# A change to a kernel

A Trainium2 kernel in raw Bass. Each change is traced through the code before it is run; then its result is given, and at the end why.

## The inputs

From the reference program:

~~~python
D_MODEL = 1024
BATCH = 1
SEQ = 256
DEPTH = 1
N_MEM = 256
SB_HEADS = 8
SB_HEAD_DIM = 64
SB_WIDTH = SB_HEADS * SB_HEAD_DIM
ML_HEADS = 4
ML_HEAD_DIM = 128
ML_WIDTH = ML_HEADS * ML_HEAD_DIM
ML_CONV = 4
ML_CHUNK = 128
XA_HEADS = 4
XA_HEAD_DIM = 128
XA_WIDTH = XA_HEADS * XA_HEAD_DIM
N_BRANCH = 3
D_FF = 2816
FF_CONV = 3
Q_BLOCK = 128
EPS = 1e-6
IN_SIZES = (SB_WIDTH, SB_WIDTH, SB_WIDTH, ML_WIDTH, ML_WIDTH, ML_WIDTH, ML_WIDTH,
            ML_HEADS, ML_HEADS, XA_WIDTH, N_BRANCH * D_MODEL)
IN_TOTAL = sum(IN_SIZES)
DEPTH_2 = 2
MEM_LEN = 256
HG_HEADS = 8
HG_KDIM = 128
HG_VDIM = 128
HG_QK_W = HG_HEADS * HG_KDIM
HG_WIDTH = HG_HEADS * HG_VDIM
HG_CHUNK = 64
MLA_HEADS = 8
MLA_NOPE = 64
MLA_ROPE = 32
MLA_VDIM = 64
MLA_WIDTH = MLA_HEADS * MLA_VDIM
MLA_Q_RANK = 256
MLA_KV_RANK = 128
ROPE_THETA = 10000.0
MEM_HEADS = 4
MEM_HDIM = 128
MEM_WIDTH = MEM_HEADS * MEM_HDIM
MIX_WIDTH = HG_WIDTH + MLA_WIDTH + MEM_WIDTH
IN_WIDTH = sum(IN_SIZES_2)
RMS_EPS = 1e-6
def setup_inputs(seed=0):
    out = dict(first_inputs(seed))
    for name, value in second_inputs(seed + 1).items():
        if name != "x":
            out[name + "_2"] = value
    return out
def setup_inputs(seed=0):
    import zlib
    import numpy as np
    out = dict(_drawn_inputs(seed))
    spreads = {}
    factors = {'g_mix': 3.499,
     'ml_conv_b': 8.0,
     'ml_b_i': 64.0,
     'ml_g_out': 8.0,
     'g_mem': 8.0,
     'xa_g_q': 8.0,
     'xa_g_k': 8.0,
     'g_ffn': 3.784,
     'ff_conv_b': 7.596,
     'mem_2': 6.149,
     'hgrn_lb_logits_2': 4.042,
     'hgrn_out_norm_2': 8.0,
     'mla_q_norm_2': 8.0,
     'mla_kv_norm_2': 8.0,
     'w_mla_uq_2': 4.52,
     'w_mla_uk_2': 5.019,
     'w_mla_uv_2': 2.892,
     'w_mem_k_2': 6.875,
     'w_mem_v_2': 5.94}
    for name, (base, spread) in spreads.items():
        noise = np.random.default_rng([zlib.crc32(name.encode()), seed]).standard_normal(out[name].shape)
        drawn = base * np.exp(spread * noise) if base else spread * noise
        out[name] = __import__('jax').numpy.asarray(drawn.astype(out[name].dtype))
    for name, factor in factors.items():
        out[name] = (out[name] * factor).astype(out[name].dtype)
    return out
~~~

## The kernel

This version passes the check below. Parts that the changes do not touch are left out, as marked.

~~~python
import contextlib
import math
import numpy as np
import concourse.bass as bass
from concourse import mybir
F32 = mybir.dt.float32
F32R = mybir.dt.float32r
U32 = mybir.dt.uint32
I32 = mybir.dt.int32
ALU = mybir.AluOpType
ACT = mybir.ActivationFunctionType
AX = mybir.AxisListType
P = 128
SEQ, DM = 256, 1024
NB = SEQ // P
KT = DM // P
EPS, LN_EPS, NEG = 1e-6, 1e-5, -1e30
LAYERS = 2
ALPHA = (2 * LAYERS) ** 0.25
SB_H, SB_D = 8, 64
ML_H, ML_D = 4, 128
XA_H, XA_D = 4, 128
D_FF = 2816
FT = D_FF // P
HG_H, HG_D = 8, 128
MLA_H, NOPE, ROPE = 8, 64, 32
QK_D = NOPE + ROPE
Q_RANK, KV_RANK = 256, 128
TRI = P + P + P
HALVES = (64, 32, 16, 8, 4, 2, 1)
SMALL = HALVES[2:]
def constants():
    i, j = np.arange(P)[:, None], np.arange(P)[None, :]
    upto = (i <= j).astype(np.float32)
    every = np.ones((P, P), np.float32)
    none = np.zeros((P, P), np.float32)
    inv = 1.0 / (np.float32(10000.0) ** (np.arange(0, ROPE, 2, dtype=np.float32) / np.float32(ROPE)))
# ... lines 38 to 51 stand in the diff
        "eights": 8.0 * every,
        "strict": np.concatenate([(i < j).astype(np.float32), every, (i < j).astype(np.float32)], 1),
        "causal": np.concatenate([upto, every, upto], 1),
        "pick": pick.reshape(P, -1),
    }
    at, n = {}, 0
    for name, a in parts.items():
        at[name] = (n, n + a.shape[1])
        n += a.shape[1]
    table = np.concatenate([np.asarray(a, np.float32) for a in parts.values()], 1)
    return np.ascontiguousarray(table), at
CONST, CONST_AT = constants()
TURN_PARTS = (6.28125, 0.0019350051879882812, 3.019916050561733e-07)
PI = 3.1415925
def by_column(*rows):
    return np.concatenate([v.reshape(-1, P).T for v in rows], 1)
PARAM_NAMES = {"block1": ("g_mix", "g_mem", "g_ffn", "ml_conv_w", "ml_conv_b"), "ffn": ("ff_conv_w", "ff_conv_b"),
               "heads": ("xa_g_q", "xa_g_k", "hgrn_out_norm_2", "mla_q_norm_2", "mla_kv_norm_2"), "logits": ("hgrn_lb_logits_2",)}
PARAMS = {"block1": 0, "ffn": 8 * KT, "heads": 8 * KT + 8 * FT, "logits": 8 * KT + 8 * FT + 10,
          "bias": 10 * KT + 8 * FT + 10, "end": 10 * KT + 8 * FT + 18}
def laid_out(inputs):
    named = {name: np.asarray(inputs[name]) for name in _INS}
    arrays = {name: np.ascontiguousarray(named[name]) for name in _WHOLE}
    bias = np.concatenate([named["ml_b_i"][0], named["ml_b_f"][0]])
    columns = [by_column(*(named[name] for name in names)) for names in PARAM_NAMES.values()]
    arrays["params"] = np.ascontiguousarray(np.concatenate([*columns, np.broadcast_to(bias, (P, 2 * ML_H))], 1))
    for name in ("mem", "mem_2"):
        arrays[name] = np.ascontiguousarray(named[name][0].T.reshape(KT, P, SEQ).transpose(1, 0, 2))
    arrays["positions"] = np.ascontiguousarray(named["positions_2"][0].reshape(NB, P).T)
# ... lines 81 to 86 left out
def wide(w, col, n=512, row=0, rows=DM):
    return [piece(w, r, 2, col, n) for r in range(row, row + rows, 2 * P)]
def block1_groups(a):
# ... lines 90 to 97 left out
    groups = [("xak", [piece(kv, k * P, 1, 0, 512) for k in range(2)] + wide(kv, 0, row=2 * P, rows=DM - 2 * P)), ("xav", wide(kv, 512))]
    groups += [(n, wide(w, o[n])) for n in ("xaq", "sbq", "sbk", "sbv", "mlq", "mlk", "mlv", "mlo")]
    groups.append(("if", [piece(w, 0, KT, o["if"], 8)]))
    for br, w_out in ((0, a["w_sb_out"][0]), (2, a["w_xa_out"][0]), (1, a["w_ml_out"][0])):
        for c in range(2):
            groups.append((f"gate{br}{c}", wide(w, o["gate"] + br * DM + c * 512)))
        for c in range(2):
            groups.append((f"out{br}{c}", wide(w_out, c * 512, rows=512)))
    groups.append(("memk", wide(a["w_mem_k_2"][0], 0)))
    groups += [(f"o{c}", wide(a["w_o"][0], c * 512)) for c in range(2)]
    groups.append(("memv", wide(a["w_mem_v_2"][0], 0)))
    up = a["w_up"][0]
    for c in range(FT // 2):
        groups.append((f"up{c}", [[(up[r:r + 2 * P, v:v + 256].rearrange("(k p) c -> p k c", p=P), 2, 256, s)
                                   for s, v in ((0, c * 256), (256, D_FF + c * 256))] for r in range(0, DM, 2 * P)]))
    for c in range(2):
        groups.append((f"down{c}", wide(a["w_down"][0], c * 512, rows=D_FF)))
    return groups
def layer_groups(a, L):
# ... lines 117 to 127 left out
    groups += [(f"memout{c}", wide(out, c * 512, row=1536, rows=512)) for c in range(2)]
# ... lines 129 to 132 left out
    groups += [(f"heads{c}", wide(out, c * 512, row=1024, rows=512) + wide(out, c * 512)) for c in range(2)]
# ... lines 134 to 140 left out
class Signals:
    def __init__(self, new):
# ... lines 143 to 246 left out
        self.hg_ca = new("hg_ca")
# ... lines 248 to 251 left out
        self.hg_zero = new("hg_zero")
        self.hg_pr = new("hg_pr")
        self.hg_cp = new("hg_cp")
# ... lines 255 to 274 left out
LEVEL_BANK = {8: 3, 7: 3, 6: 3, 5: 3, 4: 2, 3: 1, 2: 3}
GROWS = 7
def stack_kernel(nc, a, out):
    groups = [((None, name), ps) for name, ps in block1_groups(a)]
    for L in range(LAYERS):
# ... lines 280 to 283 left out
    for key, ps in groups:
# ... lines 285 to 287 left out
        elif key[1] == "memq":
            runs = [((key[0], name), b, b + 2) for b in (0, 2) for name in ("memq", "memg")]
        elif key[1] in ("heads1", "memg"):
            runs = []
        for to, b, e in runs:
            for n in range(b, e):
                number[to].append(len(pieces))
                pieces.append(shape[to][n])
    dims = [piece_dims(loads) for loads in pieces]
    loaded, per_slot = [], [0] * SLOTS
    for c, loads in enumerate(pieces):
        per_slot[c % SLOTS] += 16 * len(loads)
        loaded.append(per_slot[c % SLOTS])
    ctx = contextlib.ExitStack()
    with ctx:
        def sb(name, dims, dt=F32):
            return ctx.enter_context(nc.sbuf_tensor(name, dims, dt))
        raw = [sb(f"raw{i}", [P, 1024]) for i in range(SLOTS)]
        whi = [sb(f"whi{i}", [P, 1024], F32R) for i in range(SPLIT)]
        wlo = [sb(f"wlo{i}", [P, 1024], F32R) for i in range(SPLIT)]
        act_hi = sb("act_hi", [P, KT, SEQ], F32R)
        act_lo = sb("act_lo", [P, KT, SEQ], F32R)
        with nc.sbuf_tensor("under_y", [P, 2, FT, SEQ], F32) as under_y:
            pass
        y_hi = sb("y_hi", [P, FT, SEQ], F32R)
        y_lo = sb("y_lo", [P, FT, SEQ], F32R)
        X = sb("X", [P, NB, DM])
        const = sb("const", [P, CONST.shape[1]])
        par = sb("par", [P, PARAMS["end"]])
        lb = sb("lb", [P, 2, KT])
        cur = sb("cur", [P, 4 + 2 * KT])
        gout = sb("gout", [P, ML_H * ML_D])
        trig = sb("trig", [P, 2, NB, ROPE // 2])
        stat = sb("stat", [P, 256])
        epsb = sb("epsb", [P, 2])
# ... lines 323 to 329 stand in the diff
        def cst(name):
            b, e = CONST_AT[name]
            return const[:, b:e]
        cols1 = par[:, PARAMS["block1"]:PARAMS["ffn"]].rearrange("p (v k) -> p v k", k=KT)
        cols2 = par[:, PARAMS["ffn"]:PARAMS["heads"]].rearrange("p (v k) -> p v k", k=2 * FT)
        cols3 = par[:, PARAMS["heads"]:PARAMS["logits"]]
        logits = par[:, PARAMS["logits"]:PARAMS["bias"]].rearrange("p (v k) -> p v k", k=KT)
        rowbias = par[:, PARAMS["bias"]:PARAMS["end"]]
# ... lines 338 to 344 stand in the diff
                return v.rearrange("p (a b) -> p a b", b=dims[1])
            if len(dims) == 3:
                return v.rearrange("p (a b c) -> p a b c", b=dims[1], c=dims[2])
            return v
        ONE4 = stat[:, 244:248]
        def spread(v, n):
            return v.unsqueeze(len(v.shape)).to_broadcast([*v.shape, n])
        def over(v, n):
            return v.unsqueeze(1).to_broadcast([v.shape[0], n, *v.shape[1:]])
        def f32(v):
            return v.bitcast(F32)
        s = Signals(lambda name: ctx.enter_context(nc.semaphore(name)))
        w_loaded = [ctx.enter_context(nc.semaphore(f"w_loaded{i}")) for i in range(SLOTS)]
        evac = [ctx.enter_context(nc.semaphore(f"evacuated{i}")) for i in range(2)]
        def links(eng, sem):
            count = [0]
            def link(ins):
                count[0] += 1
                ins.then_inc(sem, 1)
                eng.wait_ge(sem, count[0])
            return link
        def done(name, L):
            return s.w_used, number[L, name][-1] + 1
# ... lines 368 to 370 left out
        def bank(name, L=None):
            return proj[place[L, name] % 2][:, :, :]
        def tiles(name, L=None):
# ... lines 374 to 380 left out
        MEM, MEM_SQ = ar(14336, KT, SEQ), ar(4096, KT, SEQ)
        MEM_SUM = MEM_SQ[:, 0, :]
        IDLE = ar(9216, SEQ)
        XN = ar(6144, NB, DM)
        QK, QKV = ar(0, 16, P), ar(2048, NB, 512)
        QK_SQ, QKT, XP, XPT = ar(3072, 16, P), ar(5120, 8, SEQ), ar(3072, 8, SEQ), ar(7168, 8, SEQ)
        SBQK, SBV = ar(9216, 8, SEQ), ar(11264, NB, 512)
        SBA, SBB = ar(0, 4, TRI), ar(1536, 4, TRI)
        PRE, CV = ar(12288, 8, SEQ), ar(14336, 8, SEQ)
        MLV = ar(4096, NB, ML_H, ML_D + 1)
        MLO = ar(5136, NB, ML_H, ML_D)
        MLD, MLW = ar(0, 4, TRI), ar(1536, 4, TRI)
        MLH, MLSQ = ar(3072, 8, P), ar(6160, 8, P)
        MLY = ar(7184, NB, ML_H, ML_D)
        ROWS = [ar(8208 + 256 * n, SEQ) for n in range(4)]
        GATE, MERGED, GTMP = ar(9232, NB, DM), ar(11280, NB, DM), ar(0, NB, 512)
        FU = [ar(n * 1024, 4, SEQ) for n in range(2)]
        FG = [ar(2048 + n * 512, 2, SEQ) for n in range(2)]
        MEM2_AT = {None: ar(14336, KT, SEQ), 0: ar(12288, KT, SEQ)}
        CK = ar(0, NB, Q_RANK + KV_RANK + ROPE)
        MQT, MGT, MKT, MV = ar(4096, 4, SEQ), ar(1024, 4, SEQ), ar(10240, 4, SEQ), ar(11264, NB, 512)
        MP, MPT = ar(6144, 8, SEQ), ar(8192, 8, SEQ)
        LQ, LK = ar(1024, NB, MLA_H, QK_D), ar(2560, NB, MLA_H, QK_D)
        LV, LGT = ar(4096, NB, 512), ar(5120, 4, SEQ)
        LQT, LKT = ar(6144, 8, SEQ), ar(8192, 8, SEQ)
        ROT = [ar(6144 + n * 256, NB, MLA_H, ROPE // 2) for n in range(4)]
        CSQ = ar(7168, 4, 256)
        LS = ar(10240, 4, TRI)
# ... lines 409 to 418 stand in the diff
        MEM_hi, MEM_lo = y_hi[:, 14:22, :], y_lo[:, 14:22, :]
        def sides(half, four):
            k, q, g = HKT[:, 4 * four, :], HQP[:, 4 * four, :], TOTAL[half]
            if half < 64:
                n, step, side = 4 * SEQ // (2 * half), 2 * half, q.offset + half - k.offset
                at, g_step, g_side = 4 * four * SEQ // half + 1, 2, -1
            else:
                n, step, side = 4, SEQ, q.offset + SEQ - half - k.offset
                at, g_step, g_side = 16 * four + 1, 4, 1
            z, across = [[step, n], [side, 2], [1, half]], [[g_step, n], [g_side, 2], [0, half]]
            if half == 1:
                z, across = [z[1], z[0]], [across[1], across[0]]
            return (bass.AP(tensor=k.tensor, offset=k.offset, ap=[k.ap[0], *z]),
                    bass.AP(tensor=g.tensor, offset=g.offset + at, ap=[g.ap[0], *across]))
        LATENT = mix[:, 0:3, :].rearrange("p n c -> p (n c)").rearrange("p (h t) -> p h t", t=TRI)
        def pair_of(v, p):
            return v[:, 2 * p:2 * p + 2, :]
        def both(v, heads, n):
            return bass.AP(tensor=v.tensor, offset=v.offset, ap=[v.ap[0], [TRI, heads], [SEQ, 2], [1, n]])
        block = ctx.enter_context(nc.Block())
        @block.sync
        def _(sp):
            for c, loads in enumerate(pieces):
# ... lines 442 to 450 left out
                    sp.wait_ge(s.w_lo, c - SLOTS + 1)
                k, n = dims[c]
                view = raw[c % SLOTS][:, 0:k * n].rearrange("p (k c) -> p k c", c=n)
                for src, _, cols, shift in loads:
                    sp.dma_start(view[:, :, shift:shift + cols], src).then_inc(w_loaded[c % SLOTS], 16)
            sp.wait_ge(s.ln_x, 4 * LAYERS - 2)
            sp.dma_start(out[0, 0:P], X[:, 0, :]).then_inc(s.out_done, 16)
            for c in range(2):
                cols = slice(c * 512, (c + 1) * 512)
                sp.wait_ge(s.ln_x, 4 * LAYERS - 1 + c)
                sp.dma_start(out[0, P:SEQ, cols], X[:, 1, cols]).then_inc(s.out_done, 16)
            sp.wait_ge(s.out_done, 48)
        @block.gpsimd
        def _(pool):
            pool.wait_ge(s.w_lo, 4 * SLOTS)
            pool.dma_start(gout[:, :], a["ml_g_out"].rearrange("l h d -> l (h d)").to_broadcast([P, 512])).then_inc(s.rows_in, 16)
            pool.dma_start(posi[:, :], a["positions"]).then_inc(s.rows_in, 16)
            mem2 = a["mem_2"]
            pool.wait_ge(s.ml_s, 1)
            pool.dma_start(MEM2_AT[None], mem2).then_inc(s.mem2_in, 16)
            for L in range(LAYERS):
                if L + 1 < LAYERS:
# ... lines 473 to 479 stand in the diff
                    pool.wait_ge(s.hg_f, 2)
                    pool.wait_ge(s.hg_z, 16 * L)
                for n, half in enumerate(HALVES[-2::-1]):
                    if n:
                        pool.wait_ge(s.hg_g, 6 * L + n)
                    parts = TOTAL[half // 2].rearrange("p (n s) -> p n s", s=2)
                    nc.gpsimd.tensor_tensor(TOTAL[half], parts[:, :, 0], parts[:, :, 1], ALU.mult).then_inc(s.hg_g, 1)
                pool.wait_ge(s.hg_o, 4 * L + 4)
                pool.dma_start(LNG[:, :], a["ln_g_2"][L:L + 1, :].to_broadcast([P, DM])).then_inc(s.ln_in, 16)
                pool.dma_start(LNB[:, :], a["ln_b_2"][L:L + 1, :].to_broadcast([P, DM])).then_inc(s.ln_in, 16)
        @block.tensor
        def _(pe):
            mm = nc.tensor.matmul
            def project(name, L, hi, lo, tile0=0, ready=None, part=None, half=None):
                g, ps, at = place[L, name], shape[L, name], number[L, name]
                begin_at, end_at = part or (0, len(ps))
                if g >= 2 and begin_at == 0:
                    pe.wait_ge(evac[g % 2], g // 2)
                o_feature, o_token = tiles(name, L), bank(name, L)
                total = sum(piece_dims(loads)[0] for loads in ps)
                seen = sum(piece_dims(loads)[0] for loads in ps[:begin_at])
                k0 = tile0 + seen
                for n in range(begin_at, end_at):
# ... lines 503 to 511 left out
                    if name.rstrip("0123456789") in FEATURE_MAJOR:
                        rows = min(cols, P)
                        for j in range(cols // rows):
                            o = o_feature[0:rows, j, :]
                            for i in range(k):
                                begin, end = seen + i == 0, seen + i == total - 1
                                wc = slice(j * rows, (j + 1) * rows)
# ... lines 519 to 521 left out
                    else:
                        for b in range(NB):
                            o = o_token[:, b, 0:cols]
                            tb = slice(b * P, (b + 1) * P)
                            for i in range(k):
                                begin, end = seen + i == 0, seen + i == total - 1
# ... lines 528 to 530 left out
                            if half is not None and n == len(ps) - 1 and b == 0:
                                last.then_inc(half, 1)
# ... lines 533 to 535 left out
            def project_by_block(name, L, hi, lo, tile0, begin_at, half):
                ps, at, o_token = shape[L, name], number[L, name], bank(name, L)
                for b in range(NB):
                    tb = slice(b * P, (b + 1) * P)
                    k0 = tile0 + sum(piece_dims(loads)[0] for loads in ps[:begin_at])
                    for n in range(begin_at, len(ps)):
# ... lines 542 to 553 left out
                        elif n == len(ps) - 1:
                            last.then_inc(half, 1)
# ... lines 556 to 581 left out
            def values(V, W, heads):
                for hh, h in enumerate(heads):
                    o = mix[64 * (h % 2):64 * (h % 2) + 64, 0, (hh // 2) * SEQ:(hh // 2 + 1) * SEQ]
                    mm(o, V[:, 0, h * 64:(h + 1) * 64], W[:, hh, 0:SEQ], start=True, stop=False)
                    last = mm(o[:, P:SEQ], V[:, 1, h * 64:(h + 1) * 64], W[:, hh, SEQ:TRI], start=False, stop=True)
# ... lines 587 to 617 left out
            for grp, more in enumerate((("mlq", "mlk"), ("mlv", "mlo"))):
# ... lines 619 to 623 left out
                for hh in range(4):
                    h = 4 * grp + hh
                    rows = slice(64 * (h % 2), 64 * (h % 2) + 64)
                    q, k = SBQK[rows, h // 2, :], SBQK[rows, 4 + h // 2, :]
                    mm(mix[:, hh, 0:SEQ], k[:, 0:P], q, start=True, stop=False, skip_group_check=True)
                    last = mm(mix[:, hh, SEQ:TRI], k[:, P:SEQ], q[:, P:SEQ], start=False, stop=False, skip_group_check=True)
# ... lines 630 to 633 left out
                for hh in range(4):
                    mm(mix[:, hh, 0:SEQ], cst("suffix"), SBB[:, hh, 0:SEQ], start=False, stop=False, skip_group_check=True)
                    mm(mix[:, hh, P:SEQ], cst("eights"), SBB[:, hh, SEQ:TRI], start=False, stop=False, skip_group_check=True)
                    last = mm(mix[:, hh, SEQ:TRI], cst("suffix"), SBB[:, hh, SEQ:TRI], start=False, stop=True, skip_group_check=True)
# ... lines 638 to 672 left out
            for h in range(ML_H):
                mm(mix[:, h, 0:SEQ], CV[:, 4 + h, 0:P], CV[:, h, :], start=True, stop=True)
                last = mm(mix[:, h, SEQ:TRI], CV[:, 4 + h, P:SEQ], CV[:, h, P:SEQ], start=True, stop=True)
# ... lines 676 to 679 left out
            for h in range(ML_H):
                for b in range(NB):
                    o = mix[:, h, b * SEQ:b * SEQ + ML_D + 1]
                    last = mm(o, MLW[:, h, b * P:(b + 1) * P], MLV[:, 0, h, :], start=True, stop=b == 0)
                    if b:
                        last = mm(o, MLW[:, h, SEQ:TRI], MLV[:, 1, h, :], start=False, stop=True)
# ... lines 686 to 713 left out
            def layer(L):
# ... lines 715 to 717 left out
                if L == 0:
                    pe.wait_ge(*out_of("down0", None))
                    turn(KT // 2, lambda k, b: X[:, b, k * P:(k + 1) * P], 0)
                    project("down1", None, y_hi, y_lo, part=(5, 11), half=s.tok_half)
# ... lines 722 to 765 left out
                def scores(grp):
                    for hh in range(4):
# ... lines 768 to 770 left out
                        for cols in ((slice(0, P), slice(P, SEQ)) if hh == 2 else (slice(0, SEQ),)):
# ... lines 772 to 776 left out
                        for c in range(3):
                            last = nc.tensor.transpose(LATENT[:, hh, c * P:(c + 1) * P], LS[:, hh, c * P:(c + 1) * P], ident)
                    last.then_inc(s.mla_pt, 1)
                def products(l):
                    at = LEVELS.index(l)
                    for four in range(2):
                        if l == 8:
                            if L:
                                pe.wait_ge(s.hg_x, 4 * four + 4)
                            else:
                                pe.wait_ge(*out_of(f"hgf{four}", L))
                            pe.wait_ge(*out_of(f"hgq{four}", L))
                        else:
                            pe.wait_ge(s.hg_z, 16 * L + 2 * (at - 1) + four + 1)
                        if l in (7, 6, 5):
                            pe.wait_ge(s.hg_cp, 6 * L + 8 - l)
                        elif l == 2:
                            pe.wait_ge(s.hg_cp, 6 * L + 4)
                        elif l == 1:
                            pe.wait_ge(s.mla_g, 2 * L + 2)
                            pe.wait_ge(s.hg_cp, 6 * L + 6)
                        elif l == 0:
                            pe.wait_ge(s.hg_cp, 6 * L + 5)
# ... lines 800 to 810 stand in the diff
                                        t, at_col = b * P + 64 * n, 64 * h + 32 * b
                                        last = mm(mix[64 * n:64 * n + 32, LEVEL_BANK[l], at_col:at_col + 32], zk[:, t:t + 32], zq[:, t + 32:t + 64], start=True, stop=True)
                            elif l == 1:
                                for b in range(NB):
                                    for j in range(2):
                                        t, at_col = b * P + 32 * j, 128 * (h % 4) + 64 * b
                                        last = mm(mix[32 * j:32 * j + 32, four, at_col:at_col + 64], zk[:, t:t + 32], zq[:, b * P + 64:b * P + P], start=True, stop=True)
                            else:
                                for j in range(4):
                                    at_col = P * (h % 4)
                                    last = mm(mix[32 * j:32 * j + 32, 2 + four, at_col:at_col + P], zk[:, 32 * j:32 * j + 32], zq[:, P:SEQ], start=True, stop=True)
                        last.then_inc(s.hg_pr, 1)
                def piece_of(name, n):
                    project(name, L, act_hi, act_lo, part=(n, n + 1))
                def outputs(p):
                    pe.wait_ge(s.hg_ca, 6 * L + (4 if p < 2 else 6))
                    for hd in range(2):
                        h, o = 2 * p + hd, mix[:, p, hd * SEQ:(hd + 1) * SEQ]
                        mm(o[:, 0:P], HV[:, 0, h * P:(h + 1) * P], AT[:, h, 0:P], start=hd == 0, stop=False, skip_group_check=True)
                        mm(o[:, P:SEQ], HV[:, 1, h * P:(h + 1) * P], AT[:, h, SEQ:TRI], start=False, stop=False, skip_group_check=True)
                    pe.wait_ge(s.hg_ca, 6 * L + 5 + p // 2)
                    for hd in range(2):
                        h, o = 2 * p + hd, mix[:, p, hd * SEQ:(hd + 1) * SEQ]
                        last = mm(o[:, P:SEQ], HV[:, 0, h * P:(h + 1) * P], AT[:, h, P:SEQ], start=False, stop=True, skip_group_check=True)
# ... lines 835 to 881 left out
                for half in range(2):
                    pe.wait_ge(*out_of(f"hgi{half}", L))
# ... lines 884 to 897 left out
                if L + 1 < LAYERS:
                    project("heads1", L, y_hi, y_lo, -4, part=(3, 6), half=s.tok_half)
# ... lines 900 to 906 left out
        def _(act):
            fn = nc.scalar.activation
            split = [0]
            def split_until(n):
                while split[0] < n:
# ... lines 912 to 916 left out
                    fn(whi[c % SPLIT][:, 0:w], raw[c % SLOTS][:, 0:w], ACT.Copy).then_inc(s.w_hi, 1)
                    split[0] += 1
            def leave(name, L, dst, func=ACT.Copy):
# ... lines 920 to 926 left out
            def leave_only(name, L, dst, func=ACT.Copy):
# ... lines 928 to 938 left out
            def turned(what, L, n, dst, scale, at=0):
# ... lines 940 to 942 left out
                for k in range(at, at + n):
                    if k % 2 == 0:
                        act.wait_ge(s.tr_done, banks + k // 2 + 1)
                    fn(dst[:, k, :], mix[:, k // 2, (k % 2) * SEQ:(k % 2 + 1) * SEQ], ACT.Copy, scale=scale(k)).then_inc(s.tr_hi, 1)
# ... lines 947 to 953 left out
            def attend_turned(i, PT):
                for h in range(4):
                    act.wait_ge(s.at_t, 4 * i + h + 1)
                    fn(PT[:, 2 * h:2 * h + 2, :], mix[:, h, :].rearrange("p (m t) -> p m t", m=2), ACT.Copy).then_inc(s.at_tk, 1)
            def attend_out(i, PB, y0, gated):
                for n in range(2):
# ... lines 960 to 965 left out
                    fn(y_hi[:, y0 + 2 * n:y0 + 2 * n + 2, :], src, ACT.Copy).then_inc(s.at_yh, 1)
# ... lines 967 to 970 left out
            nc.scalar.preload_act_table(ACT.Copy)
            def mem_upper(tiles):
                for k in tiles:
                    fn(MEM_hi[:, k, :], MEM[:, k, :], ACT.Copy, scale=cols1[:, 1, k:k + 1]).then_inc(s.mem_hi, 1)
# ... lines 975 to 997 left out
            def leave_mem(name, dst):
# ... lines 999 to 1001 left out
                for b in range(NB):
                    last = fn(dst[:, b, :], bank(name)[:, b, :], ACT.Copy, scale=FIRST_R[:, b:b + 1])
# ... lines 1004 to 1012 left out
            for j in range(8):
                if j % 2 == 0:
                    act.wait_ge(s.xa_t, j // 2 + 1)
                fn(QKT[:, j, :], mix[:, j // 2, (j % 2) * SEQ:(j % 2 + 1) * SEQ], ACT.Copy, scale=cols3[:, j // 4:j // 4 + 1]).then_inc(s.xa_tk, 1)
# ... lines 1017 to 1032 left out
            for grp in range(2):
# ... lines 1034 to 1036 left out
                z = mix[:, 0:4, 0:TRI]
# ... lines 1038 to 1052 left out
                fn(y_hi[:, 4 + 2 * grp:6 + 2 * grp, :], mix[:, 0, :].rearrange("p (j t) -> p j t", t=SEQ), ACT.Copy).then_inc(s.sb_yh, 1)
            split_until(pieces_until("if", None))
            act.wait_ge(*done("if", None))
            fn(ROWS[0][0:8, :], tiles("if")[0:8, 0, :], ACT.Copy).then_inc(out_of("if", None)[0], 1)
# ... lines 1057 to 1083 left out
            fn(MEM_hi, MEM2_AT[None], ACT.Copy).then_inc(s.mem2_hi, 1)
# ... lines 1085 to 1105 left out
            def hidden_upper(c):
                act.wait_ge(s.ff_m, c + 1)
                fn(y_hi[:, 2 * c:2 * c + 2, :], FG[c % 2], ACT.Copy).then_inc(s.ff_h, 1)
# ... lines 1109 to 1125 left out
            def layer(L):
# ... lines 1127 to 1159 left out
                for b in range(NB):
                    last = fn(LK[:, b, :, 0:NOPE], bank("uk", L)[:, b, :].rearrange("p (h d) -> p h d", h=MLA_H), ACT.Copy)
                last.then_inc(out_of("uk", L)[0], 1)
                leave("uv", L, LV)
                if L + 1 < LAYERS:
                    act.wait_ge(s.mem2_in, 16 * L + 32)
                    fn(MEM_hi, MEM2_AT[L], ACT.Copy).then_inc(s.mem2_hi, 1)
                def forgets(four):
                    name, h = f"hgf{four}", slice(4 * four, 4 * four + 4)
                    split_until(pieces_until(name, L))
                    act.wait_ge(*done(name, L))
                    fn(FORGET[:, h, :], tiles(name, L), ACT.Sigmoid)
                    fn(HKT[:, h, :], tiles(name, L), ACT.Sigmoid, scale=-1.0).then_inc(out_of(name, L)[0], 1)
                def keys(four):
                    act.wait_ge(s.hg_f, four + 1)
                    for j in range(4 * four, 4 * four + 4):
                        fn(HKT[:, j, :], HKT[:, j, :], ACT.Copy, scale=cur[:, 12 + j:13 + j]).then_inc(s.hg_x, 1)
                def shares(grp):
                    act.wait_ge(s.mla_m, 2 * L + grp + 1)
                    for hh in range(4):
                        for b, cols in enumerate((slice(0, P), slice(P, TRI))):
                            n = 4 * b + hh
                            last = fn(LS[:, hh, cols], LS[:, hh, cols], ACT.Exp, bias=stat[:, 80 + n:81 + n], accum_out=stat[:, 88 + n:89 + n])
                    last.then_inc(s.mla_e, 1)
                def shares_turned(grp):
                    act.wait_ge(s.mla_pt, 2 * L + grp + 1)
                    fn(LPT[grp], LATENT, ACT.Copy).then_inc(s.mla_ptk, 1)
                def latent_out(grp):
                    act.wait_ge(s.mla_g, 2 * L + grp + 1)
# ... lines 1189 to 1205 stand in the diff
                        src = mix[0:64, four, :].rearrange("p (h b t) -> p h b t", h=4, b=NB)
                        fn(both(AT[0:64, 4 * four:4 * four + 4, 64:P], 4, 64), src, ACT.Copy).then_inc(s.hg_ca, 1)
                def leave_128():
                    for four in range(2):
                        act.wait_ge(s.hg_pr, 18 * L + 17 + four)
                        src = mix[:, 2 + four, :].rearrange("p (h t) -> p h t", h=4)
                        fn(AT[:, 4 * four:4 * four + 4, P:SEQ], src, ACT.Copy).then_inc(s.hg_ca, 1)
                def square(p):
                    act.wait_ge(s.hg_o, 4 * L + p + 1)
                    fn(pair_of(HSQ, p), mix[:, p, :].rearrange("p (h t) -> p h t", h=2), ACT.Square).then_inc(s.hg_sq, 1)
                def square_upper(p):
                    act.wait_ge(s.hg_sq, 4 * L + p + 1)
                    fn(pair_of(y_hi, p), pair_of(HSQ, p), ACT.Copy).then_inc(s.hg_qh, 1)
                def logs(p):
                    act.wait_ge(s.hg_ss, 4 * L + p + 1)
                    src = mix[:, p, :].rearrange("p (h t) -> p h t", h=2)
                    fn(pair_of(HSQ, p), src, ACT.Ln, bias=epsb[:, 0:1], scale=1.0 / HG_D).then_inc(s.hg_sl, 1)
                def roots(p):
                    act.wait_ge(s.hg_sl, 4 * L + p + 2)
                    v = HSQ[:, 2 * p:2 * p + 4, :]
                    fn(v, v, ACT.Exp, scale=-0.5).then_inc(s.hg_r, 2)
                def rounded(p):
                    act.wait_ge(s.hg_y, 4 * L + p + 1)
                    fn(pair_of(y_hi, p), pair_of(HQT, p), ACT.Copy).then_inc(s.hg_yh, 1)
                nc.scalar.preload_act_table(ACT.Sigmoid)
                split_until(pieces_until("hgf0", L))
                for n, dst in enumerate((LQT, LKT)):
                    for pr in range(4):
                        act.wait_ge(s.mla_t, 8 * L + 4 * n + pr + 1)
                        fn(dst[0:QK_D, 2 * pr:2 * pr + 2, :], mix[0:QK_D, pr, :].rearrange("p (h t) -> p h t", h=2), ACT.Copy).then_inc(s.mla_tk, 1)
# ... lines 1236 to 1241 left out
                shares(0)
                split_until(ahead_of("hgq1", L, 1))
                split_until(ahead_of("hgq1", L, 2))
                shares_turned(0)
                leave_only("hgq1", L, HQT[:, 4:8, :])
                if L:
                    keys(1)
                split_until(ahead_of("hgi0", L, 0))
                latent_out(0)
                split_until(ahead_of("hgi0", L, 1))
                split_until(ahead_of("hgi0", L, 2))
                shares(1)
                split_until(ahead_of("hgi0", L, 3))
                split_until(ahead_of("hgi1", L, 0))
                act.wait_ge(s.mla_yl, L + 1)
                leave_only("hgi0", L, HV[:, :, 0:512])
                split_until(ahead_of("hgi1", L, 1))
                shares_turned(1)
                split_until(ahead_of("hgi1", L, 2))
                latent_out(1)
                split_until(ahead_of("hgi1", L, 3))
                split_until(ahead_of("hgg0", L, 0))
# ... lines 1264 to 1272 stand in the diff
                split_until(ahead_of("hgg1", L, 1))
                split_until(ahead_of("hgg1", L, 2))
                leave_128()
                split_until(ahead_of("hgg1", L, 3))
                split_until(ahead_of("heads0", L, 0))
                leave_only("hgg1", L, HGT[:, 4:8, :], ACT.Silu)
                nc.scalar.preload_act_table(ACT.Ln)
                for p in range(4):
                    square(p)
                    square_upper(p)
                split_until(ahead_of("heads0", L, 1))
                for p in range(4):
                    logs(p)
                roots(0)
                split_until(ahead_of("heads1", L, 0))
                roots(2)
                rounded(0)
                rounded(1)
                split_until(ahead_of("heads1", L, 1))
                rounded(2)
                rounded(3)
                for name in ("heads0", "heads1"):
# ... lines 1295 to 1303 left out
        def _(dve):
# ... lines 1305 to 1345 left out
            def attend_out(i, PB, y0, gate):
                for n in range(2):
                    hs = slice(2 * n, 2 * n + 2)
# ... lines 1349 to 1354 left out
                    y = slice(y0 + 2 * n, y0 + 2 * n + 2)
# ... lines 1356 to 1411 left out
            for b in range(NB):
                last = ts(ang[:, b * 16:(b + 1) * 16], cst("inv"), posf[:, b:b + 1], None, ALU.mult)
# ... lines 1414 to 1440 left out
            for grp, more in enumerate((("mlq", "mlk"), ("mlv", "mlo"))):
                dve.wait_ge(s.sb_a, grp + 1)
                z = mix[:, 0:4, 0:TRI]
# ... lines 1444 to 1446 left out
                tt(SBB, SBB, over(cst("strict"), 4), ALU.mult).then_inc(s.sb_m, 1)
# ... lines 1448 to 1455 left out
                tt(SBA, SBA, over(cst("strict"), 4), ALU.mult).then_inc(s.sb_w, 1)
                split_until(pieces_until(more[1], None))
                dve.wait_ge(s.sb_yh, grp + 1)
                y = slice(4 + 2 * grp, 6 + 2 * grp)
# ... lines 1460 to 1465 left out
            tt(IF, mix[:, 3, 0:16].rearrange("p (b h) -> p b h", b=NB), over(rowbias[:, :], NB), ALU.add).then_inc(s.ml_if, 1)
# ... lines 1467 to 1490 left out
            for h in range(ML_H):
                m = mix[:, h // 2, (h % 2) * SEQ:(h % 2 + 1) * SEQ]
                ts(MLD[:, h, 0:SEQ], m, acol[:, h:h + 1], 0.0, ALU.add, ALU.min)
                last = ts(MLD[:, h, SEQ:TRI], m[:, P:SEQ], acol[:, 4 + h:5 + h], 0.0, ALU.add, ALU.min)
            last.then_inc(s.ml_d, 1)
            def branch(br, c):
                name, cols = f"out{br}{c}", slice(c * 512, (c + 1) * 512)
# ... lines 1498 to 1509 left out
            link(stt(MLW, mix[:, 0:4, 0:TRI], ML_D ** -0.5, MLD, ALU.mult, ALU.mult))
            tt(MLW, MLW, over(cst("causal"), 4), ALU.mult).then_inc(s.ml_w, 1)
# ... lines 1512 to 1514 left out
            tt(mlo, mlo, over(gout[:, :], NB), ALU.mult)
# ... lines 1516 to 1559 left out
            def hidden_lower(c):
                dve.wait_ge(s.ff_h, c + 1)
                y = slice(2 * c, 2 * c + 2)
# ... lines 1563 to 1582 left out
            def layer(L):
# ... lines 1584 to 1624 left out
                for b in range(NB):
                    cos, sin = over(trig[:, 0, b, :], MLA_H), over(trig[:, 1, b, :], MLA_H)
# ... lines 1627 to 1644 left out
                    last = copy(LK[:, b, :, NOPE:QK_D], over(t, MLA_H))
# ... lines 1646 to 1651 left out
                def maxima(grp):
                    dve.wait_ge(s.mla_s, 2 * L + grp + 1)
                    link(stt(LS, LATENT, QK_D ** -0.5, over(cst("hide"), 4), ALU.mult, ALU.add))
                    nc.vector.tensor_reduce(stat[:, 80:84], LS[:, :, 0:P], AX.X, ALU.max, negate=True)
                    nc.vector.tensor_reduce(stat[:, 84:88], LS[:, :, P:TRI], AX.X, ALU.max, negate=True).then_inc(s.mla_m, 1)
                def shares(grp):
                    dve.wait_ge(s.mla_e, 2 * L + grp + 1)
                    link(nc.vector.reciprocal(stat[:, 88:96], stat[:, 88:96]))
                    tt(LS[:, :, 0:P], LS[:, :, 0:P], spread(stat[:, 88:92], P), ALU.mult)
                    tt(LS[:, :, P:TRI], LS[:, :, P:TRI], spread(stat[:, 92:96], SEQ), ALU.mult).then_inc(s.mla_p, 1)
                def latent_gated(grp):
                    dve.wait_ge(s.mla_y, 2 * L + grp + 1)
                    if grp == 0:
                        dve.wait_ge(*out_of("mlag", L))
                    tt(LY[grp], mix[:, 0, :].rearrange("p (j t) -> p j t", t=SEQ), LGT[:, 2 * grp:2 * grp + 2, :], ALU.mult).then_inc(s.mla_g, 1)
                def latent_lower(grp, signal):
                    dve.wait_ge(s.mla_yh, 2 * L + grp + 1)
                    y = slice(8 + 2 * grp, 10 + 2 * grp)
                    tt(y_lo[:, y, :], LY[grp], f32(y_hi[:, y, :]), ALU.subtract).then_inc(signal, 1)
                def grow(half, four):
                    n = HALVES[::-1].index(half)
                    dve.wait_ge(s.hg_pr, 18 * L + 2 * n + four + 3)
                    if half > 1:
                        dve.wait_ge(s.hg_g, 6 * L + n)
                    z, across = sides(half, four)
                    tt(z, z, across, ALU.mult).then_inc(s.hg_z, 1)
                def masked(l):
                    dve.wait_ge(s.hg_pr, 18 * L + 2 * LEVELS.index(l) + 2)
                    if l == 8:
                        dve.wait_ge(s.hg_zero, L + 1)
# ... lines 1682 to 1688 stand in the diff
                        for j in range(4 * four, 4 * four + 4):
                            last = stt(FORGET[:, j, :], HKT[:, j, :], cur[:, 4 + j:5 + j], FORGET[:, j, :], ALU.mult, ALU.add)
                        last.then_inc(s.hg_f, 1)
                def queries(four):
                    if L:
                        dve.wait_ge(s.hg_f, four + 1)
                    dve.wait_ge(*out_of(f"hgq{four}", L))
                    h = slice(4 * four, 4 * four + 4)
                    tt(HQP[:, h, :], HQT[:, h, :], FORGET[:, h, :], ALU.mult).then_inc(s.hg_z, 1)
                def gated(p):
                    dve.wait_ge(s.hg_sq, 4 * L + p + 1)
                    dve.wait_ge(*out_of(f"hgg{p // 2}", L))
                    tt(pair_of(HQT, p), mix[:, p, :].rearrange("p (h t) -> p h t", h=2), pair_of(HGT, p), ALU.mult).then_inc(s.hg_w, 1)
                def square_lower(p):
                    dve.wait_ge(s.hg_qh, 4 * L + p + 1)
                    tt(pair_of(y_lo, p), pair_of(HSQ, p), f32(pair_of(y_hi, p)), ALU.subtract).then_inc(s.hg_ql, 1)
                def scaled(p):
                    dve.wait_ge(s.hg_r, 4 * L + p + 1)
                    dve.wait_ge(s.hg_w, 4 * L + p + 1)
                    stt(pair_of(HQT, p), pair_of(HQT, p), cur[:, 0:1], pair_of(HSQ, p), ALU.mult, ALU.mult).then_inc(s.hg_y, 1)
                def lower(p):
                    dve.wait_ge(s.hg_yh, 4 * L + p + 1)
                    tt(pair_of(y_lo, p), pair_of(HQT, p), f32(pair_of(y_hi, p)), ALU.subtract).then_inc(s.hg_yl, 1)
# ... lines 1712 to 1778 left out
                def normed(b):
# ... lines 1780 to 1786 left out
                    for c in range(2):
                        cols = slice(c * 512, (c + 1) * 512)
# ... lines 1789 to 1843 left out
~~~

## The check

Each version is built for the chip and then run in the instruction-level simulator with its race detector on. The run must end, and the outputs must be finite and agree with the reference within bounds. A version can fail by a data race, a semaphore race, a deadlock, NaN or inf, wrong values, a read of memory that it has not written, or a refusal by the build. The simulator fills memory that was never written with NaN and refuses most reads of bytes that still belong to an earlier tile. The race detector takes semaphore waits and drains, with what follows from them, as order. Queue order serves between TensorE's matmuls and transposes, except in the row-tile case below; on another engine it does not order a compute instruction's write after an earlier compute instruction's read, whatever the distance. It also counts as data races, when nothing orders them, two engines on one PSUM bank and 32-partition quadrant, reads included; two matmuls from different row tiles of one tiling mode into one bank and quadrant; and two Pool instructions in which different Q7 cores both read or both write the same 16 partitions, the cores being counted from each operand's start partition. A wait on an engine's compute instruction covers its earlier compute instructions. Most reads of SBUF or PSUM bytes last written under another tensor's name are refused, padding included.

## Change 1, to the kernel above

~~~diff
--- before.py
+++ after.py
@@ -38,14 +38,14 @@
     pick = np.zeros((P, ML_H, P), np.float32)
     for h in range(ML_H):
         pick[h, h] = -1.0
-    node = lambda h: (i % 32 // (2 * h) == np.arange(32)[None, :] // (2 * h))
-    masks = [node(h) & (i % (2 * h) < h) & (np.arange(32)[None, :] % (2 * h) >= h) for h in SMALL]
-    masks.append(i % 32 == np.arange(32)[None, :])
+    right = lambda h: np.array([t for t in range(64) if t % (2 * h) >= h])[None, :]
+    masks = [(i % 64 // (2 * h) == right(h) // (2 * h)) & (i % (2 * h) < h) for h in SMALL]
+    masks.append(i % 64 == np.arange(64)[None, :])
     parts = {
         "ident": np.eye(P, dtype=np.float32),
         "ones": every,
         "hide": np.concatenate([np.where(i >= j, 0, NEG), none, np.where(i >= j, 0, NEG)], 1),
-        "level": np.stack(masks, 1).astype(np.float32).reshape(P, -1),
+        "level": np.concatenate(masks, 1).astype(np.float32),
         "inv": np.broadcast_to(inv.astype(np.float32), (P, ROPE // 2)),
         "tri": np.concatenate([upto, every, none, upto], 1),
         "suffix": 8.0 * (i >= j).astype(np.float32),
@@ -323,7 +323,7 @@
         posi = sb("posi", [P, NB], I32)
         turns = sb("turns", [P, NB * ROPE // 2], I32)
         arena = sb("arena", [P, 16384])
-        total = sb("total", [P, 2016])
+        total = sb("total", [P, 1024])
         ones_r = sb("ones_r", [P, P], F32R)
         proj = [ctx.enter_context(nc.psum_tensor(f"proj{i}", [P, NB, 512], F32)) for i in range(2)]
         mix = ctx.enter_context(nc.psum_tensor("mix", [P, 4, 512], F32))
@@ -338,7 +338,7 @@
         ident, ones = cst("ident"), cst("ones")
         tri = cst("tri").rearrange("p (b t) -> p b t", b=NB)
         pick = cst("pick").rearrange("p (h m) -> p h m", h=ML_H)
-        level = cst("level").bitcast(U32).rearrange("p (l t) -> p l t", t=32)
+        level = cst("level").bitcast(U32)
         def ar(at, *dims):
             v = arena[:, at:at + math.prod(dims)]
             if len(dims) == 2:
@@ -409,10 +409,11 @@
         LPT = [ar(11776, 4, TRI), ar(8192, 4, TRI)]
         LY = [ar(13312, 2, SEQ), ar(9728, 2, SEQ)]
         FORGET = const[:, CONST_AT["tri"][0]:CONST_AT["pick"][1]].rearrange("p (h t) -> p h t", t=SEQ)
-        AT, AC = ar(0, HG_H, TRI), ar(3072, 16, 32)
+        AT, AC = ar(0, HG_H, TRI), ar(3072, 16, 64)
         HKT, HQP = under_y[:, 0, 0:8, :], under_y[:, 1, 0:8, :]
-        TOTAL = {1: FORGET.rearrange("p h t -> p (h t)"), 2: total[:, 0:1024], 4: total[:, 1024:1536], 8: total[:, 1536:1792],
-                 16: total[:, 1792:1920], 32: total[:, 1920:1984], 64: total[:, 1984:2016]}
+        SPARE = [under_y[:, n, 12:14, :].rearrange("p k t -> p (k t)") for n in range(2)]
+        TOTAL = {1: FORGET.rearrange("p h t -> p (h t)"), 2: total[:, :], 4: SPARE[0], 8: SPARE[1][:, 0:256],
+                 16: SPARE[1][:, 256:384], 32: SPARE[1][:, 384:448], 64: SPARE[1][:, 448:480]}
         HQT, HSQ, HV, HGT = ar(14336, 8, SEQ), ar(10240, 8, SEQ), ar(12288, NB, DM), ar(8192, 8, SEQ)
         LNG, LNB = ar(12288, DM), ar(13312, DM)
         C_hi, C_lo = y_hi[:, 8:11, :], y_lo[:, 8:11, :]
@@ -473,7 +474,7 @@
                     pool.wait_ge(*(stage(6, None) if L == 0 else stage(STAGES2, L - 1)))
                     pool.dma_start(MEM2_AT[L], mem2).then_inc(s.mem2_in, 16)
                 pool.wait_ge(s.mla_t, 8 * L + 8)
-                nc.gpsimd.memset(arena[:, 0:3584], 0.0).then_inc(s.hg_zero, 1)
+                nc.gpsimd.memset(arena[:, 0:4096], 0.0).then_inc(s.hg_zero, 1)
                 for four in range(2):
                     pool.wait_ge(*out_of(f"hgf{four}", L))
                 if L:
@@ -800,11 +801,17 @@
                             pe.wait_ge(s.hg_ca, 6 * L + 2)
                         for h in range(4 * four, 4 * four + 4):
                             zk, zq = HKT[:, h, :], (HQT if l == 8 else HQP)[:, h, :]
-                            if l >= 3:
+                            if l == 8:
                                 for b in range(NB):
                                     for j in range(4):
                                         t, at_col = slice(b * P + 32 * j, b * P + 32 * j + 32), 64 * h + 32 * b
                                         last = mm(mix[32 * j:32 * j + 32, LEVEL_BANK[l], at_col:at_col + 32], zk[:, t], zq[:, t], start=True, stop=True)
+                            elif l >= 3:
+                                for b in range(NB):
+                                    for n in range(2):
+                                        t, at_col = slice(b * P + 64 * n, b * P + 64 * n + 64), 64 * h + 32 * b
+                                        right = zq[:, t].rearrange("p (n s t) -> p n s t", s=2, t=SMALL[l - 3])[:, :, 1, :]
+                                        last = mm(mix[64 * n:64 * n + 64, LEVEL_BANK[l], at_col:at_col + 32], zk[:, t], right, start=True, stop=True)
                             elif l == 2:
                                 for b in range(NB):
                                     for n in range(2):
@@ -1189,17 +1196,18 @@
                     fn(y_hi[:, 8 + 2 * grp:10 + 2 * grp, :], LY[grp], ACT.Copy).then_inc(s.mla_yh, 1)
                 def diagonal():
                     act.wait_ge(s.hg_cp, 6 * L + 6)
-                    for j in range(4):
-                        rows = slice(32 * j, 32 * j + 32)
-                        last = fn(both(AT[rows, :, 32 * j:32 * j + 32], HG_H, 32), AC[rows, :, :].rearrange("p (h b) t -> p h b t", b=2), ACT.Copy)
+                    act.wait_ge(s.hg_ca, 6 * L + 2)
+                    for n in range(2):
+                        rows = slice(64 * n, 64 * n + 64)
+                        last = fn(both(AT[rows, :, 64 * n:64 * n + 64], HG_H, 64), AC[rows, :, :].rearrange("p (h b) t -> p h b t", b=2), ACT.Copy)
                     last.then_inc(s.hg_at, 1)
                 def leave_32():
-                    act.wait_ge(s.hg_zero, L + 1)
+                    act.wait_ge(s.hg_cp, 6 * L + 6)
                     act.wait_ge(s.hg_pr, 18 * L + 14)
                     for n in range(2):
                         rows = slice(64 * n, 64 * n + 32)
                         src = mix[rows, LEVEL_BANK[2], :].rearrange("p (h b t) -> p h b t", h=HG_H, b=NB)
-                        fn(both(AT[rows, :, 64 * n + 32:64 * n + 64], HG_H, 32), src, ACT.Copy).then_inc(s.hg_ca, 1)
+                        fn(AC[rows, :, 32:64].rearrange("p (h b) t -> p h b t", b=NB), src, ACT.Copy).then_inc(s.hg_ca, 1)
                 def leave_64():
                     for four in range(2):
                         act.wait_ge(s.hg_pr, 18 * L + 15 + four)
@@ -1264,9 +1272,9 @@
                 leave_only("hgi1", L, HV[:, :, 512:1024])
                 for n in range(1, 4):
                     split_until(ahead_of("hgg0", L, n))
-                diagonal()
                 split_until(ahead_of("hgg1", L, 0))
                 leave_32()
+                diagonal()
                 act.wait_ge(*stage(4, L))
                 leave_only("hgg0", L, HGT[:, 0:4, :], ACT.Silu)
                 leave_64()
@@ -1682,7 +1690,15 @@
                     else:
                         dve.wait_ge(s.hg_cp, 6 * L + 8 - l)
                     src = mix[:, LEVEL_BANK[l], :].rearrange("p (n t) -> p n t", n=16)
-                    nc.vector.copy_predicated(AC, over(level[:, l - 3, :], 16), src).then_inc(s.hg_cp, 1)
+                    if l == 8:
+                        out, mask = AC.rearrange("p n (s t) -> p n s t", s=2), level[:, 160:224].rearrange("p (s t) -> p s t", s=2)
+                        src = src.unsqueeze(2).to_broadcast([P, 16, 2, 32])
+                    else:
+                        half = SMALL[l - 3]
+                        out = AC.rearrange("p n (m s t) -> p n m s t", s=2, t=half)[:, :, :, 1, :]
+                        mask = level[:, 32 * (l - 3):32 * (l - 2)].rearrange("p (m t) -> p m t", t=half)
+                        src = src.rearrange("p n (m t) -> p n m t", t=half)
+                    nc.vector.copy_predicated(out, over(mask, 16), src).then_inc(s.hg_cp, 1)
                 def forgets(four):
                     dve.wait_ge(*out_of(f"hgf{four}", L))
                     if L:
~~~

### Trace

1. The hunks in order.
- Constants: the level masks go from 6×32 columns to 5×32+64=224, over 64-row blocks.
- `total` shrinks from 2016 to 1024 columns.
- `level` becomes a flat U32 view.
- `AC` goes from (16,32) to (16,64), arena 3072:4096. `SPARE` is `under_y` tiles 12:14 of both sides and holds `TOTAL[4]` to `TOTAL[64]`.
- Pool memset: 0:3584 becomes 0:4096.
- PE: levels 7 to 3 now write 64 rows × 32 columns, with strided right-half queries. Level 8 is unchanged.
- ACT: `diagonal` copies 64×64 blocks after `leave_32`, which now fills `AC` instead of `AT`.
- DVE: `masked` gets new 4-D views.

2. Constant table. `right(1)` = 1,3,..63 and `right(16)` = 16..31,48..63: 32 entries each. The comparisons broadcast [128,1] with [1,32]. Offsets: l=3 takes 0:32, l=7 takes 128:160 and the diagonal takes 160:224. Does the shift break `FORGET`? It spans tri 512 + suffix 128 + eights 128 + strict 384 + causal 384 + pick 512 = 2048 = 8×256 and moves as a whole. `level` lies before `tri`, so forget values do not overwrite it. SBUF use: +128 bytes for `const`, −3968 for `total`, a net drop.

3. Level product, l=3: `t=SMALL[0]`=16. `zq[:, t]` of 64 columns becomes [P,2,2,16], and `[:, :, 1, :]` gives [P,2,16], 32 elements for an output of 64×32. At l=5, t=4 gives [P,8,4]. At l=7, t=1 gives [P,32,1]. Column starts are 64h+32b, up to 480, so the bank ends at 512. Rows 0:64 and 64:128 fill all partitions. The stationary operand has 64 columns and K=128, so the row tile is always the whole array and no two row tiles meet in a bank. Output start partitions are 0 and 64. Each matmul has start=True and stop=True, so clearing bits over bank × two quadrants harms no open sum; the Trainium skill's PSUM page says only bits are cleared, not data. One doubt is whether the builder accepts a [64,32] output with a [P,2,16] moving operand. The element counts agree, and the operand is one partition dim plus two free dims; no printed line shows a shape check.

4. Do the wider products hold the right numbers? After `queries`, HQP is query times own forget. For pair (2m, 2m+1) the l=7 product is right. `grow(half)` then multiplies left keys by the right sibling's total and right queries by the left sibling's total. Node membership in the mask is `i%64//(2h) == right//(2h)` and the key must be left. Each 32-row node of l=3 is therefore kept in its own 64 block, and cross-node products are masked off. They are finite, since factors are sigmoids and products.

5. Hazards of the wider reads. Level l reads HKT and HQP of the same head group as before, and waits `hg_z >= 16L+2(at-1)+four+1`: for l=7, 1 and 2; for l=3 (at=5), 9 and 10. `grow(1,0)` waits `hg_pr >= 3`, which is level 8's two plus l=7 group 0. `grow(8,1)` (n=3) waits 18L+10, which is l=4 group 1. No write meets a pending read.

6. `masked(8)`: out is AC as [P,16,2,32], the mask [P,2,32] is spread to [P,16,2,32], and src [P,16,32] is repeated over s. Row 32j+r has its diagonal at column 32(j%2)+r, whose src element is column r of block j. Correct. `masked(3)`: `p n (m s t)` gives m=2, s=2, t=16, and selecting s=1 gives [P,16,2,16]; mask and src both have 32 = 2×16. `masked(7)`: [P,16,32,1]. Three free dims are already used by `tt(z, z, across, ...)` on the same engine. Only src is in PSUM. The local `out` shadows the kernel argument inside `masked` alone, where it is always assigned first.

7. Every AC element read must be written. The memset 0:4096 covers AC's 3072:4096. Does 3584:4096 still hold live data? `LK` is 2560:4096, read by the transposes, and Pool waits `mla_t >= 8L+8`, all eight of them. `LV` begins at 4096. DVE's first AC write waits `hg_zero`.

8. `leave_32`: the source is bank 3 rows 64n..64n+31, laid out (h b t), and the target is AC columns 32:64 on those rows. A key in the left 32 and a query in the right 32: correct; no smaller level's mask selects there. Its dropped `hg_zero` wait is implied by `hg_cp >= 6L+6`, since `masked(8)` waited on it. That count also orders it after all DVE writes of AC. `hg_pr >= 18L+14` is seven levels × 2.

9. `diagonal`: it reads what `leave_32` wrote on the same engine, and `wait_ge(s.hg_ca, 6L+2)` orders that read after write; leave_32 adds exactly two. The copy takes `both(AT[rows, :, 64n:64n+64], 8, 64)`: b=0 at 64n, b=1 at 256+64n, its own block. `leave_64` writes rows 0:64 columns 64:128 and 320:384, and `leave_128` columns 128:256, both disjoint. Nothing is lost of AT's old 32-block writes.

10. PE's use of AT: `outputs` waits `hg_ca >= 6L+4` for p<2. The values 3 and 4 come from `leave_64`, issued after `diagonal`; a wait on an ACT instruction covers its earlier ones, and the table of signals stays at six per layer.

11. Could the reordering deadlock? `leave_32` needs hg_cp 6 and hg_pr 14. l=2 products wait hg_cp 6L+4. `masked(3)` needs hg_pr 18L+12. The l=0 product waits hg_ca 6L+2, after `leave_32`. The old order already had hg_cp 6 ahead of `leave_32`. The waiters on `hg_at` are in left-out lines; one placed before the l=2 products would be new trouble, but none is printed.

12. `SPARE`: Pool writes `TOTAL[4]` (512 columns, tiles 12:14 of side 0) from `TOTAL[2]`, waiting `hg_g` first; then 256, 128, 64 and 32 columns at 0, 256, 384 and 448 of side 1. Each is fully written under `under_y` before Pool's next read, and DVE waits `hg_g >= 6L+n`. In `sides`, `g.offset` and `g.ap[0]` come from the view, so the row pitch of `under_y` is carried.

13. Who else uses y tiles 12:14? `MEM_hi` is 14:22, `C_hi` 8:11, latent outputs 8:12, head outputs 0:8. `down1` reads all 22, ahead of `hgf` on PE; Pool's wait on `out_of("hgf1")` follows. The memory branch's `y0` and the position of `memout` in PE's code are left out. In the group list `memout` stands before lines 129-132 and the heads; if its reads precede `hgf1`, Pool's waits cover them. Later `y_hi` reads in layer 1 would follow that branch's own writes.

14. Weighing: values, counts and bounds all agree. The riskiest new access is Pool's write of `TOTAL[4]` over y tiles 12:14, closed on the printed side by `pool.wait_ge(*out_of(f"hgf{four}", L))`. The next risk is the multi-dim moving operand. No fault was found; the forecast is that the version passes.

Verdict before the run: it passes the check (chance of passing: 80 in 100).

### Result

The version passed the check. It also gave the right result on a Trainium2 chip.

## Why change 1 passed

A near version failed with a data race:

~~~text
RaceCondition: Single-core race (core 0)
WRITE(arena) without proper synchronization with prior op WRITE(arena) which is DVE instruction #622, but this WRITE is only synchronized with DVE instructions through #621.
Prior Instruction I-10641 : DVE CopyPredicated wait:S[hg_cp]>=5 out=[dt.float32@arena_set+3088:[[16384, 128], [32, 32], [1, 16]]] in=[dt.uint32@const_set+640:[[2928, 128], [0, 16], [1, 32]], dt.float32@mix_set+512:[[2048, 128], [1, 512]]]  update:S[hg_cp]++1
[cut]
~~~

From that version to this one:

~~~diff
--- before.py
+++ after.py
@@ -1203,5 +1203,5 @@
                     last.then_inc(s.hg_at, 1)
                 def leave_32():
-                    act.wait_ge(s.hg_zero, L + 1)
+                    act.wait_ge(s.hg_cp, 6 * L + 6)
                     act.wait_ge(s.hg_pr, 18 * L + 14)
                     for n in range(2):
~~~

`leave_32` used to write `AT`. It now writes `AC[rows, :, 32:64]`, a buffer that DVE's `copy_predicated` also writes, so ACT must wait for DVE's last write. The line that does this is `act.wait_ge(s.hg_cp, 6 * L + 6)`: `masked` runs for levels 8, 7, 6, 5, 4 and 3 and adds one each time, six per layer.

The near version kept `act.wait_ge(s.hg_zero, L + 1)` there. Its message names the earlier write: output at arena 3088 (`AC` at 3072, plus 16), mask at `const` 640, source at `mix` 512, which is bank 1. That is `masked(3)`, the sixth copy. Its access pattern covers columns 16:32 and 48:64, and 48:64 lies in ACT's target. The message cuts off before naming the later write; the differing lines make it `leave_32` (likely). There, `hg_pr >= 18L+14` reached only level 2's products, which wait `hg_cp >= 6L+4`.

The rule, from the check's statement and the message, is that cross-engine writes to the same bytes need a wait. On rows 64n to 64n+31 the level-3 mask is zero in columns 48:64, so whether the race would alter bytes on the chip is not run.

Before the change, `leave_32` wrote `AT` at arena 0:3072, apart from `AC`.

The trace in hindsight. Step 8 decided it: `hg_cp >= 6L+6` "orders it after all DVE writes of AC". Step 14's ranking is weak: it names Pool's `TOTAL[4]` as the riskiest access and leaves out `leave_32`, where the near version broke. Step 11 rests in part on left-out lines: the waiters on `hg_at` are not printed. Its claim on the l=0 product is printed, since `pe.wait_ge(s.hg_ca, 6 * L + 2)` is old line 800 and stands under `elif l == 0:`. Step 13 rests on the left-out place of the `memout` reads. The pass settles for the simulator, and the chip run for its result, the doubts over the strided moving operand, the 4-D predicated copies and the reuse of y tiles 12:14.

To carry over. When a copy on one engine is redirected into a buffer that another engine fills, give it a wait for that engine's last write there, counting predicated writes by their whole access pattern and not by the mask; its old wait may be dropped where the new one implies it.
